# A change to a kernel

A Trainium2 kernel in raw Bass. Each change is traced through the code before it is run; then its result is given, and at the end why.

## The inputs

From the reference program:

~~~python
D_MODEL = 1024
BATCH = 1
SEQ = 512
DEPTH = 2
DEC_BATCH = 8
DEC_SEQ = 16
PAST_LEN = 128
CHUNK = 64
N_EVEN = (DEPTH + 1) // 2
N_ODD = DEPTH // 2
N_HEADS = 8
N_KV_HEADS = 2
Q_PER_KV = N_HEADS // N_KV_HEADS
HEAD_DIM = 64
ATTN_WIDTH = N_HEADS * HEAD_DIM
KV_WIDTH = N_KV_HEADS * HEAD_DIM
WINDOW = 128
WINDOW_CHUNKS = WINDOW // CHUNK
N_BUCKETS = 32
MAX_DISTANCE = 128
CONV_WIDTH = D_MODEL // 2
CONV_K = 3
IN_WIDTH = ATTN_WIDTH + 2 * KV_WIDTH + 3 * CONV_WIDTH
MIX_WIDTH = ATTN_WIDTH + CONV_WIDTH
SPLIT_POINTS = (ATTN_WIDTH, ATTN_WIDTH + KV_WIDTH, ATTN_WIDTH + 2 * KV_WIDTH,
                ATTN_WIDTH + 2 * KV_WIDTH + CONV_WIDTH, ATTN_WIDTH + 2 * KV_WIDTH + 2 * CONV_WIDTH)
POOL_SIZES = (2, 4, 8, 16)
POOL_GROUPS = len(POOL_SIZES)
POOL_GROUP = D_MODEL // POOL_GROUPS
POOL_MAX = max(POOL_SIZES)
D_FF = 2816
EPS = 1e-6
NEG = -1e30
kernel_name = "hybrid_streaming_encoder_step"
_drawn_inputs = setup_inputs
def setup_inputs(seed: int = 0) -> dict:
    key = jax.random.key(seed)
    ks = jax.random.split(key, 20)
    f32 = jnp.float32
    def nrm(k, shape, s):
        return s * jax.random.normal(k, shape, f32)
    lc = min(WINDOW, PAST_LEN)
    return {
        "x_prompt": nrm(ks[0], (BATCH, SEQ, D_MODEL), 1.0),
        "x_sample": nrm(ks[1], (DEC_BATCH, DEC_SEQ, D_MODEL), 1.0),
        "cache_attn_k": nrm(ks[2], (N_EVEN, DEC_BATCH, lc, N_KV_HEADS, HEAD_DIM), 1.0),
        "cache_attn_v": nrm(ks[3], (N_EVEN, DEC_BATCH, lc, N_KV_HEADS, HEAD_DIM), 1.0),
        "cache_conv": nrm(ks[4], (N_EVEN, DEC_BATCH, CONV_K - 1, CONV_WIDTH), 1.0),
        "cache_pool": nrm(ks[5], (N_ODD, DEC_BATCH, POOL_MAX - 1, D_MODEL), 1.0),
        "norm_g": 1.0 + nrm(ks[6], (DEPTH, 3, D_MODEL), 0.05),
        "ffn_w_gate": nrm(ks[7], (DEPTH, 2, D_MODEL, D_FF), D_MODEL ** -0.5),
        "ffn_w_up": nrm(ks[8], (DEPTH, 2, D_MODEL, D_FF), D_MODEL ** -0.5),
        "ffn_w_down": nrm(ks[9], (DEPTH, 2, D_FF, D_MODEL), D_FF ** -0.5),
        "mix_w_in": nrm(ks[10], (N_EVEN, D_MODEL, IN_WIDTH), D_MODEL ** -0.5),
        "mix_w_out": nrm(ks[11], (N_EVEN, MIX_WIDTH, D_MODEL), MIX_WIDTH ** -0.5),
        "conv_w": nrm(ks[12], (N_EVEN, CONV_K, CONV_WIDTH), CONV_K ** -0.5),
        "attn_sinks": nrm(ks[13], (N_EVEN, N_HEADS), 0.5),
        "rel_bias_table": nrm(ks[14], (N_BUCKETS, N_HEADS), 0.5),
        "pool_w": nrm(ks[15], (N_ODD, POOL_GROUPS, POOL_GROUP, POOL_GROUP), POOL_GROUP ** -0.5),
        "pool_scale": 1.0 + nrm(ks[16], (N_ODD, D_MODEL), 0.1),
        "final_norm_g": 1.0 + nrm(ks[17], (D_MODEL,), 0.05),
    }
def setup_inputs(seed=0):
    import zlib
    import numpy as np
    out = dict(_drawn_inputs(seed))
    spreads = {}
    factors = {'attn_sinks': 35.656, 'rel_bias_table': 2.917}
    for name, (base, spread) in spreads.items():
        noise = np.random.default_rng([zlib.crc32(name.encode()), seed]).standard_normal(out[name].shape)
        drawn = base * np.exp(spread * noise) if base else spread * noise
        out[name] = __import__('jax').numpy.asarray(drawn.astype(out[name].dtype))
    for name, factor in factors.items():
        out[name] = (out[name] * factor).astype(out[name].dtype)
    return out
~~~

## The kernel

This version passes the check below. Parts that the changes do not touch are left out, as marked.

~~~python
from contextlib import ExitStack
import numpy as np
import concourse.bass as bass
from concourse import mybir
F32 = mybir.dt.float32
F32R = mybir.dt.float32r
ACT = mybir.ActivationFunctionType
ALU = mybir.AluOpType
AX = mybir.AxisListType
P = 128
D_MODEL, D_FF = 1024, 2816
SEQ, STREAMS, T_NEW = 512, 8, 16
TOKENS = SEQ + STREAMS * T_NEW
# ... lines 14 to 20 stand in the diff
EPS = 1e-6
# ... lines 22 to 27 stand in the diff
IN_CHUNK = {"ffn0": 0, "mix": 22, "ffn1": 31, "ffn2": 53, "pool": 75, "ffn3": 76}
IN_CHUNKS = 98
IN_UNIT = {"ffn0": 0, "mix": 44, "ffn1": 62, "ffn2": 106, "ffn3": 150}
OUT_UNIT = {"ffn0": 0, "mix": 48, "ffn1": 64, "ffn2": 112, "pool": 160, "ffn3": 176}
OUT_CHUNK = {"ffn0": 0, "mix": 24, "ffn1": 32, "ffn2": 56, "ffn3": 80}
# ... lines 33 to 38 stand in the diff
PAIRED = [(a, h) for i in range(4) for h in (0, 1) for a in (2 * i, 2 * i + 1)]
HALVES = [(a, h) for h in (0, 1) for a in range(8)]
MIX_UNITS = [(0, 0), (0, 1)] + [(2 * i + 1 + a, h) for i in range(4) for h in (0, 1) for a in (0, 1)]
ATTN_UNITS = NCHUNK + STREAMS // 2
# ... lines 43 to 48 stand in the diff
def steps(eng, n, body, peel_first=False, peel_last=False):
    lo, hi = int(peel_first), n - int(peel_last)
    if peel_first:
        body(0)
    if hi - lo == 1:
        body(lo)
    elif hi > lo:
        with eng.Fori(lo, hi) as i:
            body(i)
    if peel_last:
        body(n - 1)
def bucket_one_hot():
    out = np.zeros((NBUCKETS, LINE), np.float32)
    for i in range(LINE - 1):
# ... lines 63 to 66 left out
        else:
            b = 8
            while b < 15 and n * n >= 64 * 2 ** (b - 7):
# ... lines 70 to 84 stand in the diff
        def sbuf(name, shape, dt=F32):
            return keep(nc.sbuf_tensor(name, shape, dt))
        def over(name, shape, at, dt=F32):
            return nc.alloc_sbuf_tensor_at(name, shape, dt, offset=at)
        base = -(-nc.sbuf_base // 32) * 32
        a_hi = sbuf("a_hi", [P, 8, TOKENS], F32R)
        a_lo = sbuf("a_lo", [P, 8, TOKENS], F32R)
        out_hi = sbuf("out_hi", [P, 2, 8, P], F32R)
        out_lo = sbuf("out_lo", [P, 2, 8, P], F32R)
        A_HI, A_LO = base, base + 8 * TOKENS * 4
        OUT_HI = A_LO + 8 * TOKENS * 4
        x = sbuf("x", [P, KT, TOKENS])
        xg_hi = sbuf("xg_hi", [P, KT, TOKENS], F32R)
        xg_lo = sbuf("xg_lo", [P, KT, TOKENS], F32R)
        in_hi = sbuf("in_hi", [P, 2, 2, 8, P], F32R)
# ... lines 100 to 102 left out
        ss = sbuf("ss", [P, 2, HALF])
        rstd = sbuf("rstd", [P, 2, HALF])
        t1 = sbuf("t1", [P, 2, HALF])
        t2 = sbuf("t2", [P, 2, HALF])
        mean_w = sbuf("mean_w", [P, P])
        ident = sbuf("ident", [P, P])
        eps = sbuf("eps", [P, 8])
# ... lines 110 to 115 stand in the diff
        vs_nat = over("vs_nat", [T_NEW, STREAMS, P], arena + 4096)
        ck_t = over("ck_t", [P, STREAMS, P], arena + 8192)
# ... lines 118 to 132 left out
        kv_rows = over("kv_rows", [P, 3, P], A_HI + 18080)
        ck_nat = over("ck_nat", [P, STREAMS, P], A_LO + 12800)
        cconv_nat = over("cconv_nat", [16, CONV_T * P], A_LO + 16896)
        x_nat = over("x_nat", [P, 5, D_MODEL], A_HI)
        vec_nat = over("vec_nat", [V_ROWS, P], A_LO)
        y_nat = over("y_nat", [P, 5, D_MODEL], A_HI)
# ... lines 139 to 155 stand in the diff
        in_landed = [sem(f"in_landed{i}") for i in range(2)]
        out_landed = [sem(f"out_landed{i}") for i in range(2)]
        start_landed = [sem(f"x_landed{i}") for i in range(5)]
        vec_landed, const_landed, line_stored, bias_landed = sem("vec_landed"), sem("const_landed"), sem("line_stored"), sem("bias_landed")
        cache_landed, pool_landed = sem("cache_landed"), sem("pool_landed")
        stored = sem("stored")
        in_hi_done, in_split = sem("in_hi_done"), sem("in_split")
        out_hi_done, out_split = sem("out_hi_done"), sem("out_split")
        in_mm, in_read = sem("in_mm"), sem("in_read")
        gate_scaled, silu_done, hidden_done, hidden_hi, hidden_lo = (
            sem("gate_scaled"), sem("silu_done"), sem("hidden_done"), sem("hidden_hi"), sem("hidden_lo"))
        out_mm, x_updated = sem("out_mm"), sem("x_updated")
        sq_done, ss_done, xg_hi_done, xg_lo_done = sem("sq_done"), sem("ss_done"), sem("xg_hi_done"), sem("xg_lo_done")
        rms_done = sem("rms_done")
        mean_mm, rstd_done, ss_cleared = sem("mean_mm"), sem("rstd_done"), sem("ss_cleared")
        pool_ready, dve_ready = sem("pool_ready"), sem("dve_ready")
# ... lines 172 to 178 stand in the diff
        cache_copied = sem("cache_copied")
        u_cleared, tap0_done, conv_done = sem("u_cleared"), sem("tap0_done"), sem("conv_done")
        branch_done, branch_hi, branch_lo = sem("branch_done"), sem("branch_hi"), sem("branch_lo")
        tail_turned, tail_copied = sem("tail_turned"), sem("tail_copied")
        scores_mm, scores_biased, max_done, exp_done = sem("scores_mm"), sem("scores_biased"), sem("max_done"), sem("exp_done")
# ... lines 184 to 196 stand in the diff
            return t1[:, i]
        def attn_views(t, a):
            if t < NCHUNK:
                dst = a[:, 0:4, t * CHUNK:(t + 1) * CHUNK].rearrange("p (a g) q -> p a g q", a=2)
                src = psum[:, 4:6, 384:512].rearrange("p a (g q) -> p a g q", g=2)
            else:
                s = 2 * (t - NCHUNK)
                dst = a[:, 0:4, SEQ + s * T_NEW:SEQ + (s + 2) * T_NEW].rearrange("p j (s t) -> p s j t", s=2)
                src = psum[:, 4:6, 384:448].rearrange("p s (j t) -> p s j t", j=4)
            return dst, src
        def conv_views(j, half, tap):
            if half == 0:
# ... lines 209 to 216 stand in the diff
            def in_free(n):
                wait(sp, in_split, 2 * n - 2)
# ... lines 219 to 258 left out
            def load_pool():
                n = IN_CHUNK["pool"]
                in_free(n)
                for t in range(2):
                    src = pool_w[0, 2 * t:2 * t + 2].rearrange("g (k p) c -> p (g k) c", p=P)
                    dst = in_raw[:, n % 2, t].rearrange("p (q m) c -> p q (m c)", m=2)
                    sp.dma_start(dst, src).then_inc(in_landed[n % 2], 16)
# ... lines 266 to 272 stand in the diff
                    steps(sp, 3, lambda i: load_ffn_out(phase, layer, which, g, 2 + 2 * i))
                    if g < 2:
# ... lines 275 to 299 left out
            load_ffn("ffn1", 0, 1, start_ffn_in("ffn2", 1, 0), start_ffn_out("ffn2", 1, 0))
            load_ffn("ffn2", 1, 0, pool_then_ffn3, start_ffn_out("ffn3", 1, 1))
# ... lines 302 to 315 stand in the diff
                pe.matmul(dst, w_hi, v_hi, start=first, stop=False)
                pe.matmul(dst, w_hi, v_lo, start=False, stop=False)
                return pe.matmul(dst, w_lo, v_hi, start=False, stop=last)
# ... lines 319 to 324 stand in the diff
                for t in range(2):
                    if t and between:
# ... lines 327 to 331 left out
            def xg_ready(m, half):
                wait(pe, xg_lo_done, 16 * SPLIT_NORM[m] + (16 if half else first_half_count(m)))
            def out_unit(phase, c, d, group_k, v, half, ready):
# ... lines 335 to 341 left out
                last.then_inc(out_mm, 1)
            def ffn(phase, index):
                m = NORM[phase]
                for g, gk in enumerate(GROUPS):
                    f0 = sum(GROUPS[:g])
                    def in_body(i, peeled):
                        n = IN_CHUNK[phase] + f0 + 2 * i
                        u = IN_UNIT[phase] + 2 * f0 + 4 * i
                        for q, (j, half) in enumerate(((0, 0), (1, 0), (0, 1), (1, 1))):
# ... lines 351 to 356 stand in the diff
                        with pe.Fori(1, gk // 2) as i:
# ... lines 358 to 360 left out
                    hidden = 44 * index + 2 * (f0 + gk)
                    def out_body(i):
# ... lines 363 to 370 stand in the diff
            for half in range(2):
                for s, (tile, lo, hi) in enumerate(((0, 0, 128), (1, 0, 128), (2, 0, 64)) if half == 0 else ((2, 64, 128), (3, 0, 128), (4, 0, 128))):
                    pe.wait_ge(start_landed[tile], 16)
                for d in range(KT):
                    i = half * 8 + d
                    wait(pe, x_ready, i - 3)
                    at = 0
# ... lines 378 to 493 left out
            for p, (d, half) in enumerate(PAIRED):
                if p in (0, 2):
                    pe.wait_ge(branch_lo, 6 + 2 * half)
                    pe.wait_ge(attn_lo, ATTN_UNITS)
# ... lines 498 to 546 stand in the diff
                for t in range(2):
                    act.activation(in_hi[:, slot, t], in_raw[:, slot, t], ACT.Copy).then_inc(in_hi_done, 1)
            def out_hi_split(d, landed, k, used):
                wait(act, out_landed[d % 2], landed)
                wait(act, out_mm, used)
                act.activation(out_hi[:, d % 2, 0:k], out_raw[:, d % 2, 0:k], ACT.Copy).then_inc(out_hi_done, 1)
            def toward_norm(m, p, d, half, v):
                if v is not None:
                    act.wait_ge(x_updated, v + 1)
                wait(act, ss_done, 16 * m + p - 1)
                act.activation(sq(p % 2), x[:, d, cols(half)], ACT.Square).then_inc(sq_done, 1)
                if m in SPLIT_NORM:
                    act.activation(xg_hi[:, d, cols(half)], x[:, d, cols(half)], ACT.Copy,
                                   scale=vec[:, bass.ds(8 * m + d, 1)]).then_inc(xg_hi_done, 1)
            def ffn(phase, index):
                after = AFTER[phase]
                for g, gk in enumerate(GROUPS):
# ... lines 564 to 583 left out
                    elif end:
                        steps(act, gk // 2 - 1, in_body)
                        in_body(gk // 2 - 1, False)
# ... lines 587 to 595 stand in the diff
                                j = q - 2
                                if isinstance(i, int) and i == 3 and g == 2:
# ... lines 598 to 608 stand in the diff
                if tile == 0:
# ... lines 610 to 614 left out
            act.activation(vec[:, :], psum[:, 7, 0:V_ROWS], ACT.Copy).then_inc(vec_ready, 1)
            act.wait_ge(vec_ready, 1)
            def start_tile(i):
                half, d = i // 8, i % 8
                act.wait_ge(x_turned, i + 1)
                act.activation(x[:, d, cols(half)], psum[:, i % 4, 0:HALF], ACT.Copy).then_inc(x_ready, 1)
# ... lines 621 to 624 left out
            in_hi_split(0, 0, 0, False)
# ... lines 626 to 633 stand in the diff
            ffn("ffn0", 0)
# ... lines 635 to 719 left out
            act.activation(conv_rows[:, :], psum[0:18, 7, :], ACT.Copy).then_inc(tail_copied, 1)
            for p, (d, half) in enumerate(PAIRED):
                toward_norm(NORM["ffn1"], p, d, half, OUT_UNIT["mix"] + p)
                if half:
                    if d < 6:
# ... lines 725 to 762 stand in the diff
                for t in range(2):
                    wait(dve, in_hi_done, split + t + 1)
                    dve.tensor_tensor(in_lo[:, slot, t], in_raw[:, slot, t], in_hi[:, slot, t].bitcast(F32), ALU.subtract).then_inc(in_split, 1)
            def out_lo_split(slot, c, k):
                wait(dve, out_hi_done, c + 1)
                dve.tensor_tensor(out_lo[:, slot, 0:k], out_raw[:, slot, 0:k], out_hi[:, slot, 0:k].bitcast(F32), ALU.subtract).then_inc(out_split, 1)
            def toward_norm(m, p, d, half):
                wait(dve, sq_done, 16 * m + p + 1)
# ... lines 771 to 776 stand in the diff
                    dve.scalar_tensor_tensor(xg_lo[:, d, cols(half)], x[:, d, cols(half)], vec[:, bass.ds(8 * m + d, 1)],
                                             xg_hi[:, d, cols(half)].bitcast(F32), ALU.mult, ALU.subtract).then_inc(xg_lo_done, 1)
            def update_x(v, d, half, bank, scale):
                wait(dve, out_mm, v + 1)
# ... lines 781 to 790 stand in the diff
                for g, gk in enumerate(GROUPS):
# ... lines 792 to 818 left out
                    elif phase == "ffn3" and g == 2:
                        steps(dve, gk // 2 - 1, in_body)
# ... lines 821 to 842 stand in the diff
            dve.memset(ss[:, 1], 0.0).then_inc(ss_cleared, 1)
            dve.memset(stats[:], 0.0).then_inc(dve_ready, 1)
            dve.wait_ge(vec_ready, 1)
            for i in range(16):
                toward_norm(0, i, i % 8, i // 8)
# ... lines 848 to 855 stand in the diff
            def bias_scores(t):
# ... lines 857 to 978 left out
            for p, (d, half) in enumerate(PAIRED):
# ... lines 980 to 1050 stand in the diff
            pool.wait_ge(ident_cleared, 1)
            pool.affine_select(out=ident[:], in_=ident[:], compare_op=ALU.not_equal, fill=1.0, base=0,
# ... lines 1053 to 1079 left out
            for t in range(ATTN_UNITS):
                n = min(t + 1, 3) * CHUNK if t < NCHUNK else PAST + T_NEW
                pool.wait_ge(inv_done, t + 1)
                for q in range(4 if t < NCHUNK else 2):
                    rows = probs[:, q // 2, q % 2, 1:1 + n]
                    last = pool.tensor_scalar(rows, rows, stats[:, 2, q:q + 1], None, ALU.mult)
                last.then_inc(probs_done, 1)
# ... lines 1087 to 1128 stand in the diff
OUTPUTS = [(1, SEQ, D_MODEL), (STREAMS, T_NEW, D_MODEL), (1, 1, WINDOW, 2, HD), (1, 1, WINDOW, 2, HD), (1, 1, 2, 512),
# ... lines 1130 to 1140 left out
    for i, shape in enumerate(OUTPUTS):
# ... lines 1142 to 1145 left out
~~~

## The check

Each version is built for the chip and then run in the instruction-level simulator with its race detector on. The run must end, and the outputs must be finite and agree with the reference within bounds. A version can fail by a data race, a semaphore race, a deadlock, NaN or inf, wrong values, a read of memory that it has not written, or a refusal by the build. The simulator fills memory that was never written with NaN and refuses most reads of bytes that still belong to an earlier tile.

## Change 1, to the kernel above

~~~diff
--- before.py
+++ after.py
@@ -14,7 +14,7 @@
 HALF = TOKENS // 2
 KT = D_MODEL // P
 FT = D_FF // P
-GROUPS = (8, 8, 6)
+GROUPS = (6, 8, 8)
 CHUNK, WINDOW, HD = 64, 128, 64
 NCHUNK = SEQ // CHUNK
 PAST = 128
@@ -22,6 +22,7 @@
 SCALE = HD ** -0.5
 POOL_SIZES = (2, 4, 8, 16)
 HIST = 15
+BAND = 4 * P + 16
 NBUCKETS = 32
 LINE = 256
 CONV_T = 4
@@ -33,6 +34,7 @@
 OUT_LANDED = {"ffn0": (0, 16), "mix": (192, 48), "ffn1": (384, 16), "ffn2": (576, 16), "ffn3": (768, 16)}
 NORM = {"ffn0": 0, "mix": 1, "ffn1": 2, "ffn2": 3, "pool": 4, "ffn3": 5, "end": 6}
 SPLIT_NORM = {0: 0, 1: 1, 2: 2, 3: 3, 5: 4}
+ROWS_NORM = {4: 0, 6: 1}
 AFTER = {"ffn0": "mix", "mix": "ffn1", "ffn1": "ffn2", "ffn2": "pool", "pool": "ffn3", "ffn3": "end"}
 V_SCALE, V_CONV, V_ROWS = 56, 64, 76
 MIX_CHUNKS = [("kv", 0), ("q", 0), ("q", 1), ("conv", 0), ("conv", 1), ("conv", 2), ("conv", 3), ("gate", 0), ("gate", 1)]
@@ -43,6 +45,8 @@
 ATTN_FROM = 4
 def first_half_count(m):
     return 8 if m in (0, 5) else 14
+def first_k(phase):
+    return 8 if phase == "mix" else GROUPS[0]
 def wait(eng, sem, value):
     if not isinstance(value, int) or value > 0:
         eng.wait_ge(sem, value)
@@ -70,15 +74,23 @@
                 b += 1
         out[b + (16 if rel > 0 else 0), i] = 1.0
     return out
-def inverse_counts():
-    t = np.arange(16)
-    return np.stack([1.0 / np.minimum(t + 1, w) for w in POOL_SIZES]).astype(np.float32)
+def pooling_bands():
+    out = np.zeros((P, len(POOL_SIZES), BAND), np.float32)
+    r, c = np.arange(P)[:, None], np.arange(P)[None, :]
+    for i, w in enumerate(POOL_SIZES):
+        near = (c - r >= 0) & (c - r < w)
+        out[:, i, 0:P] = near / w - (r == c)
+        out[:, i, P:2 * P] = near / np.minimum(c + 1, w) - (r == c)
+        out[:, i, 2 * P:3 * P] = (near & (r // T_NEW == c // T_NEW)) / w - (r == c)
+        out[:, i, 3 * P:4 * P] = ((r // HIST == c // T_NEW) & (c % T_NEW - (r % HIST - HIST) < w)) / w
+        out[:, i, 4 * P:4 * P + 15] = (P + c[:, :15] - r < w) / w
+    return out
 def build(nc, ins, outs):
     (x_prompt, x_sample, cache_k, cache_v, cache_conv, cache_pool, norm_g, w_gate, w_up, w_down, w_in, w_out,
      conv_w, sinks, bias_table, pool_w, pool_scale, final_g) = ins
     (y_prompt, y_sample, new_k_p, new_v_p, new_conv_p, new_pool_p, new_k_s, new_v_s, new_conv_s, new_pool_s) = outs
     one_hot_dram = nc.inline_tensor(bucket_one_hot(), name="bucket_one_hot").ap()
-    inv_count_dram = nc.inline_tensor(inverse_counts(), name="inverse_counts").ap()
+    bands_dram = nc.inline_tensor(pooling_bands(), name="pooling_bands").ap()
     line_dram = nc.dram_tensor("bias_lines", (8, CHUNK, LINE), F32, kind="Internal").ap()
     with ExitStack() as stack:
         keep = stack.enter_context
@@ -110,6 +122,7 @@
         vec = sbuf("vec", [P, V_ROWS])
         sink_p = sbuf("sink_p", [P, 2, 2, 1])
         sink_s = sbuf("sink_s", [P, 1])
+        row_rstd = sbuf("row_rstd", [P, 8])
         stats = sbuf("stats", [P, 3, 4])
         arena = -(-nc.sbuf_base // 32) * 32
         v_nat = over("v_nat", [P, NCHUNK, P], arena)
@@ -139,17 +152,11 @@
         one_hot = over("one_hot", [NBUCKETS, LINE], A_LO + 512)
         table = over("table", [NBUCKETS, 8], A_LO + 1536)
         line = over("line", [8, LINE], A_LO + 1568)
-        hp_p = over("hp_p", [P, KT, HIST + SEQ], arena)
-        hp_s = over("hp_s", [P, KT, STREAMS, HIST + T_NEW], arena + 16864)
+        h_rows = over("h_rows", [P, 5, D_MODEL], arena)
+        h_hist = over("h_hist", [STREAMS * HIST, D_MODEL], arena + 20480)
         XG_HI, XG_LO = OUT_HI + 16384 + 20480, OUT_HI + 16384 + 2 * 20480
-        cpool_nat = over("cpool_nat", [STREAMS * HIST, D_MODEL], XG_HI)
-        inv_count = over("inv_count", [P, 4, 16], XG_LO)
-        fresh = over("fresh", [P, 2, 16], XG_LO + 256)
-        diff = over("diff", [P, 2, 2, HALF], XG_LO + 384)
-        win = over("win", [P, 2, 2, HALF + HIST], XG_LO + 5504)
-        win_s = over("win_s", [P, 2, 2, STREAMS, HIST + T_NEW], XG_LO + 10880)
-        pool_rows = over("pool_rows", [STREAMS * HIST, 2, D_MODEL], XG_HI + 4096)
-        h_tail = over("h_tail", [P, KT, STREAMS * HIST], XG_HI + 12288)
+        bands = over("bands", [P, len(POOL_SIZES), BAND], XG_HI)
+        xg = over("xg", [P, KT, TOKENS], XG_LO)
         psum = keep(nc.psum_tensor("psum", [P, 8, 512], F32))
         def sem(name):
             return keep(nc.semaphore(name))
@@ -172,7 +179,6 @@
         vec_turned, vec_ready = sem("vec_turned"), sem("vec_ready")
         x_turned, x_ready = sem("x_turned"), sem("x_ready")
         line_mm, line_ready = sem("line_mm"), sem("line_ready")
-        y_ready, y_turned, y_copied = sem("y_ready"), sem("y_turned"), sem("y_copied")
         u_done, tap1_done, tail_kept = sem("u_done"), sem("tap1_done"), sem("tail_kept")
         kv_turned, kv_copied = sem("kv_turned"), sem("kv_copied")
         vs_turned, ck_turned, cconv_turned = sem("vs_turned"), sem("ck_turned"), sem("cconv_turned")
@@ -184,13 +190,10 @@
         max_found, ident_cleared = sem("max_found"), sem("ident_cleared")
         inv_done, probs_done, probs_turned, probs_copied = sem("inv_done"), sem("probs_done"), sem("probs_turned"), sem("probs_copied")
         values_mm, attn_hi, attn_lo = sem("values_mm"), sem("attn_hi"), sem("attn_lo")
-        h_tail_ready = sem("h_tail_ready")
-        h_ready, pool_hist, pool_hist_mm, pool_step = sem("h_ready"), sem("pool_hist"), sem("pool_hist_mm"), sem("pool_step")
-        win_done, win_s_done, diff_s_done = sem("win_done"), sem("win_s_done"), sem("diff_s_done")
-        diff_done, diff_hi, diff_lo = sem("diff_done"), sem("diff_hi"), sem("diff_lo")
+        band_mm, band_hi, band_lo = sem("band_mm"), sem("band_hi"), sem("band_lo")
+        xg_done, row_sums_mm, row_rms_done, row_rstd_done = sem("xg_done"), sem("row_sums_mm"), sem("row_rms_done"), sem("row_rstd_done")
+        rows_turned, rows_left, rows_right = sem("rows_turned"), sem("rows_left"), sem("rows_right")
         kv_stored, conv_stored, rows_stored = sem("kv_stored"), sem("conv_stored"), sem("rows_stored")
-        y_copied_b = sem("y_copied_b")
-        rows_turned, rows_copied = sem("rows_turned"), sem("rows_copied")
         def cols(half, lo=0, hi=HALF):
             return slice(half * HALF + lo, half * HALF + hi)
         def sq(i):
@@ -209,8 +212,6 @@
                 return [(conv_y[:, j, 0:HALF], u_p[:, j % 2, tap:tap + HALF])]
             return [(conv_y[:, j, HALF:SEQ], u_p[:, j % 2, HALF + tap:SEQ + tap]),
                     (conv_y[:, j, SEQ:].rearrange("p (s t) -> p s t", s=STREAMS), u_s[:, j % 2, :, tap:tap + T_NEW])]
-        def g_level(level):
-            return {1: 0, 2: 1, 4: 0, 8: 1, 16: 0}[level]
         block = keep(nc.Block())
         @block.sync
         def _(sp):
@@ -266,7 +267,7 @@
             def load_ffn(phase, layer, which, next_in, next_out):
                 for g in range(3):
                     f0 = sum(GROUPS[:g]) + 2
-                    n_in = 4 if g < 2 else 2
+                    n_in = GROUPS[g] // 2 - (g == 2)
                     steps(sp, n_in, lambda i: load_ffn_in(phase, layer, which, f0 + 2 * i))
                     if g == 2:
                         next_in()
@@ -302,14 +303,14 @@
             load_one_in("ffn3", 1, 1, 1)
             load_ffn("ffn3", 1, 1, lambda: None, lambda: None)
             for tile in range(5):
-                sp.wait_ge(y_copied, tile + 1)
-                sp.wait_ge(y_copied_b, tile + 1)
+                sp.wait_ge(rows_left, 5 + tile + 1)
+                sp.wait_ge(rows_right, 5 + tile + 1)
                 dst = y_prompt[0, tile * P:(tile + 1) * P] if tile < 4 else y_sample.rearrange("s t d -> (s t) d")
                 sp.dma_start(dst, y_nat[:, tile]).then_inc(stored, 16)
             sp.wait_ge(stored, 16 * 5)
             sp.wait_ge(conv_stored, 16 * 2)
             sp.wait_ge(kv_stored, 16 * 4)
-            sp.wait_ge(rows_stored, 16 * 2)
+            sp.wait_ge(rows_stored, 16 * 9)
         @block.tensor
         def _(pe):
             def product(dst, w_hi, w_lo, v_hi, v_lo, first, last):
@@ -319,6 +320,21 @@
             def norm_mean(m, half):
                 wait(pe, ss_done, 16 * m + (16 if half else first_half_count(m)))
                 pe.matmul(psum[:, 6 + half, 0:HALF], mean_w[:], ss[:, half], start=True, stop=True).then_inc(mean_mm, 1)
+            def row_sums(r, tiles):
+                m = NORM[("pool", "end")[r]]
+                wait(pe, ss_done, 16 * m + (14 if tiles[0] == 0 else 16))
+                for tile in tiles:
+                    last = pe.matmul(psum[:, 6, tile:tile + 1], ss[:].rearrange("p a t -> p (a t)")[:, tile * P:(tile + 1) * P],
+                                     mean_w[:, 0:1], start=True, stop=True)
+                last.then_inc(row_sums_mm, 1)
+            def turn_rows(r, tile):
+                wait(pe, xg_done, 16 * r + (14 if tile < 2 else 16))
+                wait(pe, rows_left, 5 * r + tile - 1)
+                wait(pe, rows_right, 5 * r + tile - 1)
+                for d in range(KT):
+                    last = pe.transpose(psum[:, 2 * (tile % 2) + d // 4, (d % 4) * P:(d % 4 + 1) * P],
+                                        xg[:, d, tile * P:(tile + 1) * P], ident[:, :])
+                last.then_inc(rows_turned, 1)
             def in_unit(phase, n, slot, j, u, half, between=None):
                 wait(pe, in_split, 2 * n + 2)
                 wait(pe, in_read, u - 1)
@@ -351,6 +367,8 @@
                             if peeled and g == 0 and j == 0:
                                 xg_ready(m, half)
                                 norm_mean(m, half)
+                            if peeled and index == 3 and q == 1:
+                                pe.wait_ge(x_updated, OUT_UNIT["ffn3"])
                             in_unit(phase, n + j, (IN_CHUNK[phase] + j) % 2, q % 2, u + q, half)
                     if g == 0:
                         in_body(0, True)
@@ -363,8 +381,13 @@
                         c = OUT_CHUNK[phase] + 8 * g + 2 * i
                         v = OUT_UNIT[phase] + 16 * g + 4 * i
                         for q, (j, half) in enumerate(((0, 0), (1, 0), (0, 1), (1, 1))):
+                            if rows is not None and isinstance(i, int) and i == 3 and q == 3:
+                                row_sums(rows, (0, 1))
+                                turn_rows(rows, 0)
+                                turn_rows(rows, 1)
                             out_unit(phase, c + j, j, gk, v + q, half, (hidden_lo, hidden - 2 + 2 * half) if j == 0 else None)
-                    steps(pe, 4, out_body, peel_first=(index == 0 and g == 0))
+                    rows = ROWS_NORM.get(NORM[AFTER[phase]]) if g == 2 else None
+                    steps(pe, 4, out_body, peel_first=(index == 0 and g == 0), peel_last=rows is not None)
             pe.wait_ge(pool_ready, 1)
             pe.wait_ge(vec_landed, 16 * 4)
             pe.transpose(psum[:, 7, 0:V_ROWS], vec_nat[:, :], ident[0:V_ROWS, 0:V_ROWS]).then_inc(vec_turned, 1)
@@ -498,49 +521,59 @@
                 out_unit("mix", OUT_CHUNK["mix"] + d, d, 8, OUT_UNIT["mix"] + p, half, None)
             ffn("ffn1", 1)
             ffn("ffn2", 2)
-            m = NORM["pool"]
-            norm_mean(m, 0)
-            norm_mean(m, 1)
+            row_sums(0, (2, 3, 4))
+            for tile in (2, 3, 4):
+                turn_rows(0, tile)
             pe.wait_ge(pool_landed, 16 * 2)
-            for d in range(KT):
-                last = pe.transpose(psum[:, d // 4, (d % 4) * P:(d % 4) * P + STREAMS * HIST],
-                                    cpool_nat[:, d * P:(d + 1) * P], ident[0:STREAMS * HIST, 0:STREAMS * HIST])
-            last.then_inc(pool_hist_mm, 1)
-            pe.wait_ge(pool_hist, 2)
-            pe.wait_ge(h_tail_ready, 1)
-            for d in range(KT):
-                pe.transpose(psum[0:HIST, d // 4, (d % 4) * P:(d % 4 + 1) * P], hp_p[:, d, SEQ:SEQ + HIST], ident[:, :])
-                last = pe.transpose(psum[0:STREAMS * HIST, 2 + d // 4, (d % 4) * P:(d % 4 + 1) * P], h_tail[:, d, :], ident[:, :])
-            last.then_inc(rows_turned, 1)
+            pe.wait_ge(rows_left, 5)
+            pe.wait_ge(rows_right, 5)
+            pe.wait_ge(x_updated, OUT_UNIT["pool"])
+            for i in range(2 * KT):
+                g, half, d = i // 4, i // 2 % 2, 2 * (i // 4) + i % 2
+                wait(pe, band_lo, i - 3)
+                dst = psum[:, 4 + (i + 2) % 4]
+                c = slice(d * P, d * P + P)
+                own, first, new, old = (bands[:, g, k * P:(k + 1) * P] for k in range(4))
+                spill = bands[:, g, 4 * P:4 * P + 15]
+                if half == 0:
+                    parts = [(0, first, 0), (1, own, 128), (2, own[:, 0:64], 256), (0, spill, 128), (1, spill, 256)]
+                else:
+                    parts = [(2, own[:, 64:128], 0), (3, own, 64), (4, new, 192), (2, spill, 64)]
+                for q, (tile, band, at) in enumerate(parts):
+                    last = pe.matmul(dst[:, at:at + band.shape[1]], h_rows[:, tile, c], band, start=(q == 0), stop=(half == 0 and q == 4))
+                if half:
+                    last = pe.matmul(dst[:, 192:320], h_hist[:, c], old[0:STREAMS * HIST], start=False, stop=True)
+                last.then_inc(band_mm, 1)
             n = IN_CHUNK["pool"]
             pe.wait_ge(in_split, 2 * n + 2)
             for p, (d, half) in enumerate(HALVES):
                 v = OUT_UNIT["pool"] + p
                 wait(pe, x_updated, v - 1)
-                pe.wait_ge(diff_lo, 4 * half + d // 2 + 1)
+                pe.wait_ge(band_lo, min(4 * (d // 2) + 2 * half + 2, 16))
                 for k in range(2):
                     block_at = ((d // 2) * 2 + k) * 2 + d % 2
-                    last = product(psum[:, 4 + p % 2, 0:HALF], in_hi[:, n % 2, block_at // 8, block_at % 8],
+                    last = product(psum[:, 2 + p % 2, 0:HALF], in_hi[:, n % 2, block_at // 8, block_at % 8],
                                    in_lo[:, n % 2, block_at // 8, block_at % 8],
                                    a_hi[:, (d // 2) * 2 + k, cols(half)], a_lo[:, (d // 2) * 2 + k, cols(half)], k == 0, k == 1)
                 last.then_inc(out_mm, 1)
             ffn("ffn3", 3)
-            m = NORM["end"]
-            norm_mean(m, 0)
-            norm_mean(m, 1)
-            for tile in range(5):
-                pe.wait_ge(y_ready, 8 if tile < 2 else 16)
-                wait(pe, y_copied, tile - 1)
-                wait(pe, y_copied_b, tile - 1)
-                for d in range(KT):
-                    last = pe.transpose(psum[:, 2 * (tile % 2) + d // 4, (d % 4) * P:(d % 4 + 1) * P],
-                                        x[:, d, tile * P:(tile + 1) * P], ident[:, :])
-                last.then_inc(y_turned, 1)
+            row_sums(1, (2, 3, 4))
+            for tile in (2, 3, 4):
+                turn_rows(1, tile)
         @block.scalar
         def _(act):
             def rms(m, half):
-                act.wait_ge(mean_mm, 2 * m + half + 1)
+                act.wait_ge(mean_mm, 2 * SPLIT_NORM[m] + half + 1)
                 act.activation(rstd[:, half], psum[:, 6 + half, 0:HALF], ACT.Sqrt, bias=eps[:, 0:1]).then_inc(rms_done, 1)
+            def row_rms(r, part):
+                act.wait_ge(row_sums_mm, 2 * r + part + 1)
+                c = slice(0, 2) if part == 0 else slice(2, 5)
+                act.activation(row_rstd[:, c], psum[:, 6, c], ACT.Sqrt, bias=eps[:, 0:1]).then_inc(row_rms_done, 1)
+            def rows_out(r, tile):
+                act.wait_ge(rows_turned, 5 * r + tile + 1)
+                act.wait_ge(row_rstd_done, 2 * r + (1 if tile < 2 else 2))
+                act.activation((h_rows, y_nat)[r][:, tile, 0:512], psum[:, 2 * (tile % 2)], ACT.Copy,
+                               scale=row_rstd[:, tile:tile + 1]).then_inc(rows_left, 1)
             def in_hi_split(slot, n_by_two, used, after_q):
                 wait(act, in_landed[slot], 32 * (n_by_two + 1) + 32 * after_q)
                 wait(act, in_mm, used)
@@ -587,9 +620,16 @@
                     else:
                         steps(act, gk // 2, in_body, peel_last=(index == 0 and g == 2))
                     landed0, per = OUT_LANDED[phase]
+                    rows = ROWS_NORM.get(NORM[after]) if g == 2 else None
                     def out_body(i):
                         v = OUT_UNIT[phase] + 16 * g + 4 * i
                         for q in range(4):
+                            if rows is not None and isinstance(i, int) and i == 3 and q == 3:
+                                if rows == 0:
+                                    act.wait_ge(conv_stored, 16 * 2)
+                                row_rms(rows, 0)
+                                rows_out(rows, 0)
+                                rows_out(rows, 1)
                             if g == 2:
                                 toward_norm(NORM[after], 4 * i + q, 2 * i + q % 2, q // 2, v + q)
                             if q >= 2:
@@ -598,11 +638,11 @@
                                     if after == "mix" or after == "end":
                                         continue
                                     nxt = "ffn3" if after == "pool" else after
-                                    out_hi_split(j, OUT_LANDED[nxt][0] + OUT_LANDED[nxt][1], 8, v + q + 1)
+                                    out_hi_split(j, OUT_LANDED[nxt][0] + OUT_LANDED[nxt][1], first_k(nxt), v + q + 1)
                                 else:
                                     k = gk if not (isinstance(i, int) and i == 3) else GROUPS[g + 1]
                                     out_hi_split(j, landed0 + per * (4 * g + i + 2), k, v + q + 1)
-                    steps(act, 4, out_body, peel_last=g > 0)
+                    steps(act, 4, out_body, peel_last=g != 1)
             for tile in range(5):
                 src = x_prompt[0, tile * P:(tile + 1) * P] if tile < 4 else x_sample.rearrange("s t d -> (s t) d")
                 act.dma_start(x_nat[:, tile], src).then_inc(start_landed[tile], 16)
@@ -626,8 +666,8 @@
             for i in range(8, 16):
                 start_tile(i)
             in_hi_split(1, 0, 0, False)
-            out_hi_split(0, 16, 8, 0)
-            out_hi_split(1, 16, 8, 0)
+            out_hi_split(0, 16, GROUPS[0], 0)
+            out_hi_split(1, 16, GROUPS[0], 0)
             act.wait_ge(line_mm, 1)
             act.activation(line[:, :], psum[0:8, 5, 0:LINE], ACT.Copy).then_inc(line_ready, 1)
             act.wait_ge(dve_ready, 1)
@@ -725,38 +765,25 @@
                         landed = OUT_LANDED["mix"][0] + 48 * ((d + 2) // 2 + 1)
                     else:
                         landed = OUT_LANDED["ffn1"][0] + 16
-                    out_hi_split(d, landed, 8, OUT_UNIT["mix"] + p + 1)
+                    out_hi_split(d % 2, landed, 8 if d < 6 else GROUPS[0], OUT_UNIT["mix"] + p + 1)
             ffn("ffn1", 1)
             ffn("ffn2", 2)
-            rms(NORM["pool"], 0)
-            rms(NORM["pool"], 1)
-            act.wait_ge(conv_stored, 16 * 2)
-            act.wait_ge(pool_hist_mm, 1)
-            for b in range(2):
-                act.activation(hp_s[:, 4 * b:4 * b + 4, :, 0:HIST],
-                               psum[:, b].rearrange("p (a c) -> p a c", a=4)[:, :, 0:STREAMS * HIST].rearrange("p a (s t) -> p a s t", s=STREAMS),
-                               ACT.Copy).then_inc(pool_hist, 1)
-            act.wait_ge(rows_turned, 1)
-            act.activation(pool_rows[0:HIST, 0], psum[0:HIST, 0:2], ACT.Copy).then_inc(rows_copied, 1)
-            act.activation(pool_rows[:, 1], psum[0:STREAMS * HIST, 2:4], ACT.Copy).then_inc(rows_copied, 1)
-            for i in range(8):
-                half, g = i // 4, i % 4
-                act.wait_ge(diff_done, i + 1)
-                if half:
-                    act.wait_ge(diff_s_done, g + 1)
-                act.activation(a_hi[:, 2 * g:2 * g + 2, cols(half)], diff[:, i % 2], ACT.Copy).then_inc(diff_hi, 1)
-            act.wait_ge(rows_stored, 16 * 2)
+            row_rms(0, 1)
+            for tile in (2, 3, 4):
+                rows_out(0, tile)
+            for i in range(2 * KT):
+                half, d = i // 2 % 2, 2 * (i // 4) + i % 2
+                act.wait_ge(band_mm, i + 1)
+                act.activation(a_hi[:, d, cols(half)], psum[:, 4 + (i + 2) % 4, 0:HALF], ACT.Copy).then_inc(band_hi, 1)
             for p, (d, half) in enumerate(HALVES):
                 toward_norm(NORM["ffn3"], p, d, half, OUT_UNIT["pool"] + p)
             n = IN_CHUNK["pool"]
             wait(act, out_mm, OUT_UNIT["pool"] + 16)
             in_hi_split(n % 2, (n + 2) // 2, 0, True)
             ffn("ffn3", 3)
-            rms(NORM["end"], 0)
-            rms(NORM["end"], 1)
-            for tile in range(5):
-                act.wait_ge(y_turned, tile + 1)
-                act.activation(y_nat[:, tile, 0:512], psum[:, 2 * (tile % 2)], ACT.Copy).then_inc(y_copied, 1)
+            row_rms(1, 1)
+            for tile in (2, 3, 4):
+                rows_out(1, tile)
         @block.vector
         def _(dve):
             def in_lo_split(slot, split):
@@ -771,6 +798,8 @@
                 wait(dve, ss_done, 16 * m + p)
                 dve.wait_ge(ss_cleared, 2 * m + 2)
                 dve.tensor_tensor(ss[:, half], ss[:, half], sq(p % 2), ALU.add).then_inc(ss_done, 1)
+                if m in ROWS_NORM:
+                    dve.tensor_scalar(xg[:, d, cols(half)], x[:, d, cols(half)], vec[:, bass.ds(8 * m + d, 1)], None, ALU.mult).then_inc(xg_done, 1)
                 if m in SPLIT_NORM:
                     sm = SPLIT_NORM[m]
                     wait(dve, xg_hi_done, 16 * sm + p + 1)
@@ -781,10 +810,19 @@
                 dve.scalar_tensor_tensor(x[:, d, cols(half)], psum[:, bank, 0:HALF], scale, x[:, d, cols(half)],
                                          ALU.mult, ALU.add).then_inc(x_updated, 1)
             def norm_factor(m, half):
-                dve.wait_ge(rms_done, 2 * m + half + 1)
+                dve.wait_ge(rms_done, 2 * SPLIT_NORM[m] + half + 1)
                 dve.reciprocal(rstd[:, half], rstd[:, half]).then_inc(rstd_done, 1)
                 dve.memset(ss[:, half], 0.0).then_inc(ss_cleared, 1)
-                dve.wait_ge(rstd_done, 2 * m + half + 1)
+                dve.wait_ge(rstd_done, 2 * SPLIT_NORM[m] + half + 1)
+            def row_factor(r, part):
+                dve.wait_ge(row_rms_done, 2 * r + part + 1)
+                c = slice(0, 2) if part == 0 else slice(2, 5)
+                dve.reciprocal(row_rstd[:, c], row_rstd[:, c]).then_inc(row_rstd_done, 1)
+                dve.wait_ge(row_rstd_done, 2 * r + part + 1)
+            def rows_out(r, tile):
+                dve.wait_ge(rows_turned, 5 * r + tile + 1)
+                dve.tensor_scalar((h_rows, y_nat)[r][:, tile, 512:1024], psum[:, 2 * (tile % 2) + 1], row_rstd[:, tile:tile + 1],
+                                  None, ALU.mult).then_inc(rows_right, 1)
             def ffn(phase, index):
                 m, after = NORM[phase], AFTER[phase]
                 dve.wait_ge(ss_done, 16 * m + 16)
@@ -821,22 +859,29 @@
                         in_body(gk // 2 - 1, split=False)
                     else:
                         steps(dve, gk // 2, in_body)
+                    rows = ROWS_NORM.get(NORM[after]) if g == 2 else None
                     def out_body(i):
                         v = OUT_UNIT[phase] + 16 * g + 4 * i
                         for q in range(4):
                             half, b = q // 2, q % 2
+                            if rows is not None and isinstance(i, int) and i == 3 and q == 3:
+                                if rows == 0:
+                                    dve.wait_ge(conv_stored, 16 * 2)
+                                row_factor(rows, 0)
+                                rows_out(rows, 0)
+                                rows_out(rows, 1)
                             update_x(v + q, 2 * i + b, half, 4 + b, 0.5)
-                            if g == 2:
-                                toward_norm(NORM[after], 4 * i + q, 2 * i + b, half)
                             if half:
                                 last = isinstance(i, int) and i == 3
                                 if last and g == 2:
                                     if after not in ("mix", "end"):
                                         nxt = "ffn3" if after == "pool" else after
-                                        out_lo_split(b, OUT_CHUNK[nxt] + b, 8)
+                                        out_lo_split(b, OUT_CHUNK[nxt] + b, first_k(nxt))
                                 else:
                                     out_lo_split(b, OUT_CHUNK[phase] + 8 * g + 2 * i + 2 + b, GROUPS[g + 1] if last else gk)
-                    steps(dve, 4, out_body, peel_last=g > 0)
+                            if g == 2:
+                                toward_norm(NORM[after], 4 * i + q, 2 * i + b, half)
+                    steps(dve, 4, out_body, peel_last=g != 1)
             dve.memset(mean_w[:], 1.0 / D_MODEL)
             dve.memset(eps[:], EPS)
             dve.memset(ss[:, 0], 0.0).then_inc(ss_cleared, 1)
@@ -848,8 +893,8 @@
                 if i == 7:
                     in_lo_split(0, 0)
             in_lo_split(1, 2)
-            out_lo_split(0, 0, 8)
-            out_lo_split(1, 1, 8)
+            out_lo_split(0, 0, GROUPS[0])
+            out_lo_split(1, 1, GROUPS[0])
             ffn("ffn0", 0)
             def keys(t):
                 return min(t + 1, 3) * CHUNK if t < NCHUNK else PAST + T_NEW
@@ -980,71 +1025,26 @@
                 update_x(OUT_UNIT["mix"] + p, d, half, 4 + d % 2, 1.0)
                 toward_norm(NORM["ffn1"], p, d, half)
                 if half:
-                    out_lo_split(d % 2, OUT_CHUNK["mix"] + d + 2, 8)
+                    out_lo_split(d % 2, OUT_CHUNK["mix"] + d + 2, 8 if d < 6 else GROUPS[0])
             ffn("ffn1", 1)
             ffn("ffn2", 2)
-            m = NORM["pool"]
-            g_of = lambda mm, d: vec[:, 8 * mm + d:8 * mm + d + 1]
-            for half in range(2):
-                norm_factor(m, half)
-                if half == 0:
-                    dve.wait_ge(conv_stored, 16 * 2)
-                    dve.memset(hp_p[:, :, 0:HIST], 0.0)
-                for d in range(KT):
-                    if half == 0:
-                        dve.scalar_tensor_tensor(hp_p[:, d, HIST:HIST + HALF], x[:, d, 0:HALF], g_of(m, d), rstd[:, 0],
-                                                 ALU.mult, ALU.mult).then_inc(h_ready, 1)
-                    else:
-                        w = SEQ - HALF
-                        dve.scalar_tensor_tensor(hp_p[:, d, HIST + HALF:], x[:, d, HALF:SEQ], g_of(m, d), rstd[:, 1, 0:w], ALU.mult, ALU.mult)
-                        dve.scalar_tensor_tensor(hp_s[:, d, :, HIST:], x[:, d, SEQ:].rearrange("p (s t) -> p s t", s=STREAMS), g_of(m, d),
-                                                 rstd[:, 1, w:].rearrange("p (s t) -> p s t", s=STREAMS), ALU.mult, ALU.mult).then_inc(h_ready, 1)
-            dve.wait_ge(h_ready, 16)
-            dve.wait_ge(pool_landed, 16 * 2)
-            wins = 0
-            for i in range(8):
-                half, g = i // 4, i % 4
-                w = POOL_SIZES[g]
-                t0, nt = (0, HALF) if half == 0 else (HALF, SEQ - HALF)
-                tiles = slice(2 * g, 2 * g + 2)
-                src, level, size = hp_p[:, tiles, t0 + 16 - w:t0 + HIST + nt], 1, nt + w - 1
-                while level < w:
-                    size -= level
-                    dst = win[:, g_level(level), :, 0:size]
-                    dve.tensor_tensor(dst, src[:, :, 0:size], src[:, :, level:level + size], ALU.add).then_inc(win_done, 1)
-                    wins += 1
-                    dve.wait_ge(win_done, wins)
-                    src, level = dst, 2 * level
-                wait(dve, diff_lo, i - 1)
-                h = hp_p[:, tiles, HIST + t0:HIST + t0 + nt]
-                first = 16 if half == 0 else 0
-                if first:
-                    for t in range(2):
-                        dve.tensor_tensor(fresh[:, t], src[:, t, 0:16], inv_count[:, g], ALU.mult)
-                for t in range(2):
-                    last = dve.scalar_tensor_tensor(diff[:, i % 2, t, first:nt], src[:, t, first:nt], 1.0 / w, h[:, t, first:nt], ALU.mult, ALU.subtract)
-                if first:
-                    last.then_inc(win_done, 1)
-                    wins += 1
-                    dve.wait_ge(win_done, wins)
-                    last = dve.tensor_tensor(diff[:, i % 2, :, 0:16], fresh[:], h[:, :, 0:16], ALU.subtract)
-                last.then_inc(diff_done, 1)
-                dve.wait_ge(diff_done, i + 1)
-                dve.wait_ge(diff_hi, i + 1)
-                dve.tensor_tensor(a_lo[:, tiles, cols(half)], diff[:, i % 2], a_hi[:, tiles, cols(half)].bitcast(F32), ALU.subtract).then_inc(diff_lo, 1)
+            row_factor(0, 1)
+            dve.memset(ss[:], 0.0).then_inc(ss_cleared, 2)
+            for tile in (2, 3, 4):
+                rows_out(0, tile)
+            for i in range(2 * KT):
+                half, d = i // 2 % 2, 2 * (i // 4) + i % 2
+                dve.wait_ge(band_hi, i + 1)
+                dve.tensor_tensor(a_lo[:, d, cols(half)], psum[:, 4 + (i + 2) % 4, 0:HALF], a_hi[:, d, cols(half)].bitcast(F32),
+                                  ALU.subtract).then_inc(band_lo, 1)
             for p, (d, half) in enumerate(HALVES):
-                update_x(OUT_UNIT["pool"] + p, d, half, 4 + p % 2, vec[:, V_SCALE + d:V_SCALE + d + 1])
+                update_x(OUT_UNIT["pool"] + p, d, half, 2 + p % 2, vec[:, V_SCALE + d:V_SCALE + d + 1])
                 toward_norm(NORM["ffn3"], p, d, half)
             in_lo_split(IN_CHUNK["pool"] % 2, 2 * (IN_CHUNK["pool"] + 2))
             ffn("ffn3", 3)
-            m = NORM["end"]
-            for half in range(2):
-                norm_factor(m, half)
-                for d in range(KT):
-                    dve.scalar_tensor_tensor(x[:, d, cols(half)], x[:, d, cols(half)], g_of(m, d), rstd[:, half], ALU.mult, ALU.mult).then_inc(y_ready, 1)
-            for tile in range(5):
-                dve.wait_ge(y_turned, tile + 1)
-                dve.tensor_copy(y_nat[:, tile, 512:1024], psum[:, 2 * (tile % 2) + 1]).then_inc(y_copied_b, 1)
+            row_factor(1, 1)
+            for tile in (2, 3, 4):
+                rows_out(1, tile)
         @block.gpsimd
         def _(pool):
             pool.memset(ident[:], 0.0).then_inc(ident_cleared, 1)
@@ -1087,42 +1087,15 @@
             pool.wait_ge(tail_copied, 1)
             pool.dma_start(new_conv_p[0, 0], conv_rows[0:2, :]).then_inc(conv_stored, 16)
             pool.dma_start(new_conv_s[0].rearrange("s t c -> (s t) c"), conv_rows[2:18, :]).then_inc(conv_stored, 16)
-            pool.wait_ge(out_mm, OUT_UNIT["pool"])
-            pool.dma_start(cpool_nat[:, :], cache_pool[0].rearrange("s t c -> (s t) c")).then_inc(pool_landed, 16)
-            pool.dma_start(inv_count[:, :, :].rearrange("p a b -> p (a b)"),
-                           bass.AP(inv_count_dram.tensor, 0, [[0, P], [1, 64]])).then_inc(pool_landed, 16)
-            pool.wait_ge(h_ready, 16)
-            pool.tensor_copy(h_tail[:, :, :].rearrange("p k (s t) -> p k s t", s=STREAMS), hp_s[:, :, :, T_NEW:]).then_inc(h_tail_ready, 1)
-            pool.wait_ge(pool_hist, 2)
-            wins = 0
-            for g in range(4):
-                w = POOL_SIZES[g]
-                level, size = 1, T_NEW + w - 1
-                wait(pool, diff_s_done, g)
-                srcs = [hp_s[:, 2 * g + t, :, 16 - w:] for t in range(2)]
-                while level < w:
-                    size -= level
-                    dsts = [win_s[:, g_level(level), t, :, 0:size] for t in range(2)]
-                    for t in range(2):
-                        last = pool.tensor_tensor(dsts[t], srcs[t][:, :, 0:size], srcs[t][:, :, level:level + size], ALU.add)
-                    last.then_inc(win_s_done, 1)
-                    wins += 1
-                    pool.wait_ge(win_s_done, wins)
-                    srcs, level = dsts, 2 * level
-                for t in range(2):
-                    last = pool.tensor_scalar(win_s[:, g_level(w), t, :, 0:T_NEW], srcs[t][:, :, 0:T_NEW], 1.0 / w, None, ALU.mult)
-                last.then_inc(win_s_done, 1)
-                wins += 1
-                pool.wait_ge(win_s_done, wins)
-                pool.wait_ge(diff_lo, g + 3)
-                for t in range(2):
-                    last = pool.tensor_tensor(diff[:, g % 2, t, SEQ - HALF:].rearrange("p (s t) -> p s t", s=STREAMS),
-                                              win_s[:, g_level(w), t, :, 0:T_NEW], hp_s[:, 2 * g + t, :, HIST:], ALU.subtract)
-                last.then_inc(diff_s_done, 1)
-                if g == 0:
-                    pool.wait_ge(rows_copied, 2)
-                    pool.dma_start(new_pool_p[0, 0], pool_rows[0:HIST, 0]).then_inc(rows_stored, 16)
-                    pool.dma_start(new_pool_s[0].rearrange("s t c -> (s t) c"), pool_rows[:, 1]).then_inc(rows_stored, 16)
+            pool.wait_ge(out_mm, OUT_UNIT["ffn2"] + 32)
+            pool.wait_ge(conv_stored, 16 * 2)
+            pool.dma_start(h_hist[:, :], cache_pool[0].rearrange("s t c -> (s t) c")).then_inc(pool_landed, 16)
+            pool.dma_start(bands[:, :, :], bands_dram).then_inc(pool_landed, 16)
+            pool.wait_ge(rows_left, 5)
+            pool.wait_ge(rows_right, 5)
+            pool.dma_start(new_pool_p[0, 0], h_rows[P - HIST:P, 3]).then_inc(rows_stored, 16)
+            for i in range(STREAMS):
+                pool.dma_start(new_pool_s[0, i], h_rows[i * T_NEW + 1:(i + 1) * T_NEW, 4]).then_inc(rows_stored, 16)
 INPUTS = ["x_prompt", "x_sample", "cache_attn_k", "cache_attn_v", "cache_conv", "cache_pool", "norm_g", "ffn_w_gate",
           "ffn_w_up", "ffn_w_down", "mix_w_in", "mix_w_out", "conv_w", "attn_sinks", "rel_bias_table", "pool_w",
           "pool_scale", "final_norm_g"]
~~~

### Trace

1. The hunks in order.
   - `GROUPS` becomes (6, 8, 8). `BAND = 528`, `ROWS_NORM = {4: 0, 6: 1}` and `first_k` are new.
   - `pooling_bands` replaces the inverse counts.
   - Buffers: `row_rstd`, `h_rows` (arena), `h_hist` (arena + 20480), `bands` (XG_HI) and `xg` (XG_LO) replace `hp_p`, `hp_s`, `win` and their companions.
   - Semaphores `band_*`, `row_*`, `rows_*` and `xg_done` are new.
   - sync: `n_in` and the final waits (`rows_left`, `rows_right`, `rows_stored` 144).
   - tensor: `row_sums` into bank 6, `turn_rows` into banks 0-3, band matmuls into banks 4-7, pool products into banks 2-3.
   - scalar and vector: `row_rms`, `row_factor`, `rows_out`, and `mean_mm`/`rms_done` indexed by `SPLIT_NORM`.
   - gpsimd: loads of `h_hist` and `bands` after `out_mm >= OUT_UNIT["ffn2"] + 32`, then nine stores from `h_rows`.

2. Group sizes. In `load_ffn`, `n_in = GROUPS[g] // 2 - (g == 2)` gives 3, 4, 3. That loads chunks 2-7, 8-15 and 16-21 of the phase, 22 with the first pair. After g=0 the next out chunks hold 8 rows, so `peel_last=g != 1` peels i=3 and picks `GROUPS[1] = 8`. For g=1 the unpeeled `gk` is 8 and the next group is 8 as well. At phase ends `first_k` gives 8 for mix and 6 otherwise, and the first splits use `GROUPS[0]`. The consumers match. The body of the out loader is left out.

3. Is the counting of `ss_cleared` still right? Two initial memsets give 2, and norms 0-3 add 2 each, giving 10. `toward_norm(4)` waits for 2*4+2 = 10. Then `dve.memset(ss[:], 0.0).then_inc(ss_cleared, 2)` gives 12, which is what norm 5 needs, and norm 5's factor gives 14 for norm 6. The memset follows `row_factor(0, 1)`, which waits for the ACT square root, which waits for the last `row_sums`; the tensor reads of `ss` are over. The increment by 2 is unusual: the Trainium skill's overview gives compute increments as 1. The printed lines show no builder check on it, so it remains a small build risk.

4. `mean_mm`, `rms_done`, `rstd_done`: calls now come only for norms 0, 1, 2, 3, 5, mapped to 0-4, so waits run 1 to 10 without a gap.

5. Does the mid-body row work deadlock? At i=3, q=3 the tensor engine waits for `ss_done >= 16*4 + 14 = 78`. PAIRED positions 12 and 13 are half 0 of d=6 and 7, so the vector engine reaches 78 at q=1, before its own q=3 wait. `xg_done` reaches 14 there too. ACT waits for `row_sums_mm` 1, the vector engine for `row_rms_done` 1, then both for `rows_turned`. `turn_rows` tile 1 waits for `rows_left >= 0`. None of these needs output unit q=3. Tiles 0 and 1 are columns 0-255, inside half 0, so 14 suffices; tile 2 crosses column 320 and takes the 16 case. No cycle forms.

6. Bank 6: part 1 of `row_sums` needs `ss_done` 80, which the vector engine posts only after `row_factor(rows, 0)`, hence after ACT read columns 0:2. Part 1 writes 2:5. Ordered.

7. `xg` lies on `xg_lo`. Its first write for norm 4 follows `update_x`, which waits for the first output unit of g=2, `out_mm >= 145`. The input matmuls of g=2 precede that unit on the tensor queue, and the tensor-engine page states that matmuls complete in program order. So the last reads of `xg_lo` are finished before `xg` is written. That count, 145, is worth comparing with every other overlay on the XG buffers.

8. Band geometry for half 0: tile 0 at 0:128, tile 1 at 128:256, `own[:, 0:64]` at 256:320, spills at 128 and 256. For half 1: second half of tile 2 at 0:64, tile 3 at 64:192, `new` at 192:320, spill at 64, history at 192:320. One start per bank, later columns overwrite where the bit is clear and add where set. This is the right sum, with `- (r == c)` subtracting h. `wait(pe, band_lo, i - 3)` frees bank 4 + (i+2)%4 after four uses.

9. `bands` lies on XG_HI. XG_HI = OUT_HI + 16384 + 20480: `out_hi` and `out_lo` take 16384 bytes and `x` takes 8*640*4 = 20480, so XG_HI is the start of `xg_hi`. `bands` is 4*528*4 = 8448 bytes per partition; each d of `xg_hi` is 2560 bytes, so d=0, 1, 2 and part of 3 are overwritten.

10. When does that load start? `pool.wait_ge(out_mm, OUT_UNIT["ffn2"] + 32)` is 112 + 32 = 144. In ffn2 each group has 16 output units: g=0 gives 113-128, g=1 gives 129-144, g=2 gives 145-160. The tensor program runs `for g`: input bodies, then output bodies. So 144 is reached at the last output unit of g=1, before g=2's input units. Those are 8 chunks times 2 halves times gate and up halves of the chunk layout, all products over the input `xg_hi`/`xg_lo`. The body of `in_unit` is partly left out, but `xg_ready` guards just these buffers for it and no other copy of the input exists.

11. Does another wait close it? The next line, `conv_stored >= 32`, was met back in the mix phase. The two DMAs follow with nothing else. The removed line waited for `OUT_UNIT["pool"]` = 160, which came after all g=2 input reads. The value 144 is one short of 145, the first count that implies the g=2 input units are over. The DMA therefore writes `xg_hi` d=0..3 while the tensor engine still streams it for up to 8 chunks, with no semaphore between.

12. `h_hist` at arena + 20480 is loaded at the same point; the arena's attention and conv buffers are finished by then as `conv_stored` and the mix outputs show, and ffn2 does not read the printed ones.

13. Later reuse: ACT writes `xg_hi` for norm 5 after `x_updated` of the first pool unit, behind every band matmul. `h_rows` stores are waited for at the end (144 = 9*16), and nothing later overwrites the arena in the printed lines. `y_nat` covers `a_hi`, whose last readers are the ffn3 output units of g=2; ordering of unit q=3 against `rows_out(1, 0)` matters. `y_nat` tile 0 occupies A_HI bytes 0-4095 and tile 1 4096-8191, i.e. `a_hi` d=0..3, while output unit q=3 at i=3 still has to read all eight `a_hi` rows. That unit is issued after `turn_rows`, and `rows_out(1, 0)` waits only for `rows_turned` 6. This is a second unordered overlap, met later.

14. Weighing. The first fault met is the `bands` DMA into `xg_hi` during ffn2's g=2 input matmuls; nothing orders it on any schedule, and the detector should report it before wrong values are compared. The `y_nat` overlap in ffn3 is a second race of the same kind. The increment of 2 is the only build risk. The forecast is a data race.

Verdict before the run: it fails with a data race (chance of passing: 4 in 100).

### Result

The version failed with a data race.

~~~text
RaceCondition: Single-core race (core 0)
WRITE(bands_77) without proper synchronization with prior op READ(xg_hi) which is PE instruction #9920, but this WRITE is only synchronized with PE instructions through #9917. The current op is SDMA packets on SWDGE queue 0 (qPoolDynamic) engines 0,1,2,3,4,5,6,7,8,9,10,11,12,13,14,15 (#45 on engine 0).
Prior Instruction I-6385 :  PE Matmult out=[dt.float32@psum_set:[[4096, 128], [1, 320]]] in=[dt.float32r@xg_hi_set:[[5120, 128], [1, 320]], dt.float32r@in_lo_set+2048:[[4096, 128], [1, 128]]] start_tensor_calc=False stop_tensor_calc=False tile_size=(128, 128) tile_position=(0, 0) 
Current Instruction I-14747 :  PL DMACopy out=[dt.float32@bands_77_set:[[2112, 128], [1, 2112]]] in=[dt.float32@pooling_bands_set:[[2112, 128], [1, 2112]]] queue=qPoolDynamic mode=Copy oob_is_err=True cce_op=AluOpType.bypass single_packet=False ant_dge_precooked=False  update:S[pool_landed]+=16
~~~

## Trying a fix

Steps 10 and 11 found it: WRITE(bands_77) races READ(xg_hi) by PE #9920, since `OUT_UNIT["ffn2"] + 32` orders only through #9917. The pool needs count 145. Step 13's `y_nat` overlap needs both writers to wait for `out_mm` 224, the last `a_hi` read.

~~~diff
--- before.py
+++ after.py
@@ -628,4 +628,6 @@
                                 if rows == 0:
                                     act.wait_ge(conv_stored, 16 * 2)
+                                else:
+                                    act.wait_ge(out_mm, OUT_UNIT["ffn3"] + 48)
                                 row_rms(rows, 0)
                                 rows_out(rows, 0)
@@ -868,4 +870,6 @@
                                 if rows == 0:
                                     dve.wait_ge(conv_stored, 16 * 2)
+                                else:
+                                    dve.wait_ge(out_mm, OUT_UNIT["ffn3"] + 48)
                                 row_factor(rows, 0)
                                 rows_out(rows, 0)
@@ -1088,5 +1092,5 @@
             pool.dma_start(new_conv_p[0, 0], conv_rows[0:2, :]).then_inc(conv_stored, 16)
             pool.dma_start(new_conv_s[0].rearrange("s t c -> (s t) c"), conv_rows[2:18, :]).then_inc(conv_stored, 16)
-            pool.wait_ge(out_mm, OUT_UNIT["ffn2"] + 32)
+            pool.wait_ge(out_mm, OUT_UNIT["ffn2"] + 33)
             pool.wait_ge(conv_stored, 16 * 2)
             pool.dma_start(h_hist[:, :], cache_pool[0].rearrange("s t c -> (s t) c")).then_inc(pool_landed, 16)
~~~

Count 145 follows every g=2 input matmul of ffn2, and 224 follows the last output unit of ffn3. The new waits could only deadlock if that unit needed later work of either engine; `turn_rows(1, 1)` needs `rows_left` and `rows_right` 5, already reached, and its bank likely needs `x_updated` 222, reached at q=1. Left-out lines on group sizes and PSUM banks remain the main risk, so a pass is likely but not sure. Chance of passing: 77 in 100.

The patched version passed the check.

The pass shows the reported race gone and no deadlock from the two `out_mm` waits of 224, in the simulator, not on a chip. The patch cures the fault. It gives up running `rows_out` for tiles 0 and 1 of ffn3 beside the last output unit. `row_rms` and `row_factor` need no such wait, which could stand after them. The `y_nat` hunks were not tested alone. The forecast's bank count was a guess at left-out lines.

## Why change 1 failed

A DMA over a matmul operand needs a count that only comes after the operand's last read. The TensorE page has matmuls complete in program order, so the next group's first output count gives that. The removed wait for `OUT_UNIT["pool"]` gave it before. A chip would be harmed too: nothing holds the load back, so matmuls could read pooling bands as activations (not run).

The trace in hindsight. The forecast was right, by the real cause; steps 10 and 11 decided it. Recounted, two details are off, and neither touches the verdict. Step 1 calls the `rows_*` semaphores new, but `rows_turned` and `rows_stored` were already in the earlier version. Step 13 says `rows_out(1, 0)` waits only for `rows_turned`, but it also waits for `row_rstd_done`, which does not order it behind output unit q=3 either.

Step 13's second race, `y_nat` on `a_hi`, was not in the message. The printed lines bear it out: the tensor queue issues output unit q=3 after `turn_rows(1, 1)`, and nothing held the row writers until that unit was done. The patched version orders both writers behind it, but no run had that race alone.

The pass settles step 3's doubt about the increment of 2 for the build and simulator only. Step 10 rested partly on the left-out body of `in_unit`, which the message confirms. Step 11's claim that `conv_stored` was already met, and step 12's arena lifetimes, rested on unprinted timing and left-out lines.

To carry over. When a buffer is laid over a matmul operand and its load is gated by an output count, compute which phase and group that count ends in. Check that every matmul that still has to read the buffer's old contents comes before that count on the tensor queue; the count that closes one group does not cover the input matmuls of the next.
